# A change to a kernel

A Trainium2 kernel in Tile. Each change is traced through the code before it is run; then its result is given, and at the end why.

## The inputs

From the reference program:

~~~python
D_MODEL = 1024
BATCH = 1
SEQ = 512
DEPTH = 2
N_ATT_HEADS = 8
HEAD_DIM = 64
ATT_W = N_ATT_HEADS * HEAD_DIM
N_IDX_HEADS = 4
IDX_DIM = HEAD_DIM
INDEX_TOPK_MAX = 256
Q_BLOCK = 128
D_SSM = D_MODEL
SSM_HEAD_DIM = 64
N_SSM_HEADS = D_SSM // SSM_HEAD_DIM
N_GROUPS = 2
D_STATE = 128
CONV_K = 4
CHUNK = 128
CONV_CH = D_SSM + 2 * N_GROUPS * D_STATE
ROPE_THETA = 10000.0
EPS = 1e-6
NEG = -1e30
IN_SIZES = (ATT_W, HEAD_DIM, HEAD_DIM, ATT_W,
            N_IDX_HEADS * IDX_DIM, IDX_DIM, N_IDX_HEADS,
            D_SSM, CONV_CH, N_SSM_HEADS,
            D_MODEL, D_MODEL)
N_IN = sum(IN_SIZES)
kernel_name = 'hybrid_dsa_ssd_gated_merge_adaln'
_drawn_inputs = setup_inputs
def setup_inputs(seed: int = 0) -> dict:
    key = jax.random.key(seed)
    ks = jax.random.split(key, 16)
    f32 = jnp.float32
    x = jax.random.normal(ks[0], (BATCH, SEQ, D_MODEL), f32)
    c = jax.random.normal(ks[1], (BATCH, D_MODEL), f32)
    w_ada = jax.random.normal(ks[2], (DEPTH, D_MODEL, 3 * D_MODEL), f32) * (0.5 * D_MODEL ** -0.5)
    b_ada = jax.random.normal(ks[3], (DEPTH, 3 * D_MODEL), f32) * 0.02
    norm_g = 1.0 + 0.05 * jax.random.normal(ks[4], (DEPTH, D_MODEL), f32)
    w_in = jax.random.normal(ks[5], (DEPTH, D_MODEL, N_IN), f32) * D_MODEL ** -0.5
    conv_w = jax.random.normal(ks[6], (DEPTH, CONV_K, CONV_CH), f32) * CONV_K ** -0.5
    conv_b = jax.random.normal(ks[7], (DEPTH, CONV_CH), f32) * 0.02
    dt0 = jnp.exp(jax.random.uniform(ks[8], (DEPTH, N_SSM_HEADS), f32, math.log(1e-3), math.log(1e-1)))
    dt_bias = dt0 + jnp.log(-jnp.expm1(-dt0))
    a_log = jnp.log(jax.random.uniform(ks[9], (DEPTH, N_SSM_HEADS), f32, 1.0, 16.0))
    d_skip = 1.0 + 0.1 * jax.random.normal(ks[10], (DEPTH, N_SSM_HEADS), f32)
    ssm_norm_g = 1.0 + 0.05 * jax.random.normal(ks[11], (DEPTH, D_SSM), f32)
    w_branch_a = jax.random.normal(ks[12], (DEPTH, ATT_W, D_MODEL), f32) * ATT_W ** -0.5
    w_branch_s = jax.random.normal(ks[13], (DEPTH, D_SSM, D_MODEL), f32) * D_SSM ** -0.5
    w_out = jax.random.normal(ks[14], (DEPTH, D_MODEL, D_MODEL), f32) * D_MODEL ** -0.5
    final_g = 1.0 + 0.05 * jax.random.normal(ks[15], (D_MODEL,), f32)
    return {'x': x, 'c': c, 'w_ada': w_ada, 'b_ada': b_ada, 'norm_g': norm_g, 'w_in': w_in,
            'conv_w': conv_w, 'conv_b': conv_b, 'dt_bias': dt_bias, 'a_log': a_log, 'd_skip': d_skip,
            'ssm_norm_g': ssm_norm_g, 'w_branch_a': w_branch_a, 'w_branch_s': w_branch_s,
            'w_out': w_out, 'final_g': final_g}
def setup_inputs(seed=0):
    import zlib
    import numpy as np
    out = dict(_drawn_inputs(seed))
    spreads = {}
    factors = {'b_ada': 2.943, 'norm_g': 3.164, 'conv_b': 8.0, 'd_skip': 3.542, 'ssm_norm_g': 4.864}
    for name, (base, spread) in spreads.items():
        noise = np.random.default_rng([zlib.crc32(name.encode()), seed]).standard_normal(out[name].shape)
        drawn = base * np.exp(spread * noise) if base else spread * noise
        out[name] = __import__('jax').numpy.asarray(drawn.astype(out[name].dtype))
    for name, factor in factors.items():
        out[name] = (out[name] * factor).astype(out[name].dtype)
    return out
~~~

## The kernel

This version passes the check below. Parts that the changes do not touch are left out, as marked.

~~~python
from contextlib import ExitStack
import numpy as np
import concourse.bass as bass
import concourse.tile as tile
from concourse import mybir
from concourse._compat import with_exitstack
from concourse.masks import make_identity
F32 = mybir.dt.float32
F32R = mybir.dt.float32r
AF = mybir.ActivationFunctionType
OP = mybir.AluOpType
PSUM = bass.MemoryType.PSUM
DRAM = bass.MemoryType.DRAM
D, L, DEPTH = 1024, 512, 2
KT = D // 128
NB = L // 128
EPS = 1e-6
NEG = -1e30
GONE = -3e38
TOPK = 128
NKS = 468
LN_SET = "natural_log_exp_and_others"
EXP_SET = "exp_and_others"
SILU_SET = "silu_and_others"
P_NG, P_BA, P_CW, P_CB, P_SG, P_DS, P_DTB, P_AL = 0, 8, 32, 80, 92, 100, 108, 124
P_L = 140
P_FG = 2 * P_L
P_C = P_FG + 8
P_N = P_C + 8
NPRE = 1
CHAIN = 1
NOSYNC = mybir.DependencyInfo(mybir.DependencyClass.NoSync, mybir.DependencyReason.DATA)
MORDER = "p0 p1 N1 p2 y0 y1 p3 y2 p4 y3 p5 y4 p6 y5 p7 y6 y7 A a0 a1 a2 a3 a4 a5 a6 a7"
C_TRI, C_CAUS, C_COS, C_SIN = 0, 128, 256, 512
C_N = 768
W_PRIO = 2000
RAWB = 3
TMPB = 5
WB = 3
AHEAD = 4
E_PRIO = 300
ADA0 = lambda i: 1
ATT_PRIO = 2300
PT_PRIO = 0
MG_PRIO = 2300
OFIRST = 0
OSPLIT = 6
ADA1 = lambda i: i % 2
P_ACT = 2
ORDER = "s0 s1 s2 s3 b0 b1 b2 b3 x0 x1 x2 x3 x4 x5 x6 x7 I S z0 g0 z1 g1 z2 g2 z3 g3 N0 z4 g4 z5 g5 z6 g6 z7 g7"
R_INDEX = 1
R_TOPK_X = 0.1
R_TOPK_Z = 0.25
R_TOPK_S = 1
R_SSD = 1
R_ATT = 1
@with_exitstack
def trunk(ctx, tc, x, c, wk, wq, wt, wa, ada, pk, cst, out, dbg=lambda l, n, ap: None):
    nc = tc.nc
    pe, act, dve, pool, sp = nc.tensor, nc.scalar, nc.vector, nc.gpsimd, nc.sync
    def sbuf(name, bufs=1):
        return ctx.enter_context(tc.tile_pool(name=name, bufs=bufs))
    consts, slots, wp, tmp, small = (sbuf(n) for n in ("consts", "slots", "wp", "tmp", "small"))
    ps = ctx.enter_context(tc.tile_pool(name="ps", bufs=1, space=PSUM))
    dram = ctx.enter_context(tc.tile_pool(name="dr", bufs=1, space=DRAM))
    BUFS = {"mm": 3, "av": 1, "qk": 2, "tr": 2}
    def bank(tag, dt=F32):
        return ps.tile([128, 512], dt, name=tag, tag=tag, bufs=BUFS[tag])
    def scratch(dt=F32):
        return tmp.tile([128, 512], dt, name="tmp", tag="tmp", bufs=TMPB)
    def slot(tag, shape, dt):
        return slots.tile(shape, dt, name=tag, tag=tag)
    def sm(shape, name, bufs=1):
        return small.tile(shape, F32, name=name, tag=name, bufs=bufs)
    def raw(ap):
        return ap.bitcast(F32)
    prm = consts.tile([128, P_N], F32, name="prm")
    sp.dma_start(prm, pk)
    cb = slot("G1", [128, D], F32)
    cbs = dram.tile([1, D], F32, name="cbs")
    crow = slot("G2", [1, D], F32)
    sp.dma_start(crow, c)
    aw = [slot(t, [128, n, D], F32) for t, n in (("C", 4), ("S", 4), ("A", 4), ("D2", 2), ("B1", 2))]
    aws = [t[:, i] for t in aw for i in range(t.shape[1])]
    def load_ada(k):
        sp.dma_start(aws[2 * k], ada[0, k])
        sp.dma_start(aws[2 * k + 1], ada[0, 8 + k])
    for k in range(NPRE):
        load_ada(k)
    xt = slot("X", [128, KT, L], F32)
    for j in range(4):
        sp.dma_start(xt[:, 2 * j:2 * j + 2], x[:, 2 * j:2 * j + 2])
    ctab = consts.tile([128, 256], F32, name="ctab")
    idt = scratch()
    make_identity(nc, idt[:, :128])
    identr = consts.tile([128, 128], F32R, name="identr")
    dve.tensor_copy(identr, idt[:, :128])
    ident = raw(identr)
    ones = consts.tile([128, 128], F32, name="ones")
    dve.memset(ones, 1.0)
    epst = consts.tile([128, 1], F32, name="epst")
    dve.memset(epst, EPS)
    tri = ctab[:, C_TRI:C_TRI + 128]
    caus = ctab[:, C_CAUS:C_CAUS + 128]
    vz = [consts.tile([128, NB, 192], F32R, name=f"vz{i}") for i in range(2)]
    for t in vz:
        pool.memset(raw(t), 0.0)
    for i in range(2):
        p = bank("qk")
        pe.matmul(p, ones[:1], crow[:, i * 512:i * 512 + 512], start=True, stop=True)
        act.activation(cb[:, i * 512:i * 512 + 512], p, AF.Silu)
    pool.dma_start(cbs[:], cb[:1])
    def par(l, off, n=1):
        o = l * P_L + off
        return prm[:, o:o + n]
    mods = [consts.tile([128, 24], F32, name=f"mod{l}") for l in range(DEPTH)]
    gsc = [consts.tile([128, KT], F32, name=f"gsc{l}") for l in range(DEPTH)]
    cvh = [consts.tile([128, 60], F32, name=f"cvh{l}") for l in range(DEPTH)]
    for l in range(DEPTH):
        dve.tensor_scalar(cvh[l], par(l, P_CW, 60), 0.5, None, op0=OP.mult)
    tail = []
    def chain(ins):
        if CHAIN:
            if tail:
                tc.add_manual_dep(ins.ins, tail[-1].ins.name, NOSYNC)
            tail.append(ins)
    def ada_block(l, b, cb, w, link=lambda ins: None):
        m = mods[l][:, b:b + 1]
        link(dve.scalar_tensor_tensor(w, w, 1.0, cb, op0=OP.mult, op1=OP.mult, accum_out=m))
        link(dve.tensor_add(m, m, par(l, P_BA + b)))
        if 8 <= b < 16:
            j = b - 8
            link(dve.scalar_tensor_tensor(gsc[l][:, j:j + 1], m, 1.0, par(l, P_NG + j), op0=OP.add, op1=OP.mult))
    class W:
        def __init__(self):
            self.src, self.loaded, self.ready, self.cb = [], {}, {}, None
            self.late, self.extra, self.keep = 10 ** 9, None, {}
        def add(self, ap, n):
            self.src.append((ap, n, None))
            return len(self.src) - 1
        def add_ada(self, l, b):
            self.src.append((ada[l, b], 1024, (l, b)))
        def load(self, i):
            if i < len(self.src) and i not in self.loaded and (i < self.late or self.extra is not None):
                ap, n, _ = self.src[i]
                if i >= self.late and i % 2:
                    r = self.extra[i // 2 % 2]
                else:
                    r = wp.tile([128, 1024], F32, name="raw", tag="raw", bufs=RAWB)
                sp.dma_start(r[:, :n], ap)
                self.loaded[i] = r
        def split(self, i):
            if i in self.ready:
                return
            self.load(i)
            _, n, mod = self.src[i]
            r = self.loaded[i]
            if mod is not None:
                ada_block(*mod, self.cb, r)
                self.ready[i] = None
                return
            if i in self.keep:
                hi, lo = self.keep[i]
            else:
                hi = wp.tile([128, 1024], F32R, name="whi", tag="whi", bufs=WB)
                lo = wp.tile([128, 1024], F32R, name="wlo", tag="wlo", bufs=WB)
            with tc.high_priority(W_PRIO):
                act.copy(hi[:, :n], r[:, :n])
                dve.tensor_sub(lo[:, :n], r[:, :n], raw(hi[:, :n]))
            self.ready[i] = (hi, lo)
        def get(self, i):
            j, ahead = i, 0
            while j < len(self.src) and ahead < AHEAD:
                if self.src[j][2] is not None and self.cb is None or j >= self.late and self.extra is None:
                    break
                self.load(j)
                self.split(j)
                ahead += self.src[j][2] is None
                j += 1
            for k in range(j, j + (4 if i >= self.late else RAWB)):
                self.load(k)
            return self.ready[i]
    w = W()
    gens = []
    def tick():
        for g in list(gens):
            g[2] += g[1]
            while g[2] >= 1:
                g[2] -= 1
                try:
                    if next(g[0]) == "wait":
                        g[2] = 0
                        break
                except StopIteration:
                    gens.remove(g)
                    break
    def spawn(gen, rate=1.0):
        gens.append([gen, rate, 0.0])
    def rate(name, r):
        for g in gens:
            if g[0].__name__ == name:
                g[1] = r
    def finish(*names):
        live = [g for g in gens if not names or g[0].__name__ in names]
        while live:
            for g in list(live):
                try:
                    next(g[0])
                except StopIteration:
                    live.remove(g)
                    if g in gens:
                        gens.remove(g)
    def run(main):
        for _ in main:
            tick()
    def block(i, n, rh, rl, out, cols=slice(0, L), ks=None):
        hi, lo = w.get(i)
        for k in ks or range(n):
            h, lw = hi[:, k * 128:(k + 1) * 128], lo[:, k * 128:(k + 1) * 128]
            pe.matmul(out, h, rh[:, k, cols], start=k == 0, stop=False)
            pe.matmul(out, h, rl[:, k, cols], start=False, stop=False)
            pe.matmul(out, lw, rh[:, k, cols], start=False, stop=k == n - 1)
            if k % 2:
                yield
    def rstd_from(r, sums, count, newton, link=lambda ins: None):
        n = r.shape[-1]
        if newton:
            act.activation(r, sums, AF.Abs_reciprocal_sqrt, bias=epst, scale=1.0 / count)
        else:
            act.activation(r, sums, AF.Ln, bias=epst, scale=1.0 / count)
            act.activation(r, r, AF.Exp, scale=-0.5)
        if newton:
            v, t = scratch()[:, :n], scratch()[:, :n]
            link(dve.tensor_scalar(v, sums, 1.0 / count, EPS, op0=OP.mult, op1=OP.add))
            link(dve.scalar_tensor_tensor(t, v, -0.5, r, op0=OP.mult, op1=OP.mult))
            link(dve.tensor_mul(t, t, r))
            link(dve.scalar_tensor_tensor(r, t, 1.5, r, op0=OP.add, op1=OP.mult))
    def add_sq(acc, src, first):
        if first:
            act.activation(acc, src, AF.Square)
        else:
            s = scratch()[:, :src.shape[-1]]
            act.activation(s, src, AF.Square)
            dve.tensor_add(acc, acc, s)
    HALVES = (slice(0, 256), slice(256, 512))
    rst = consts.tile([128, L], F32, name="rst")
    sums = bank("av")
    acc = scratch()
    for k in range(KT):
        add_sq(acc, xt[:, k], k == 0)
    pe.matmul(sums, ones, acc, start=True, stop=True)
# ... lines 252 to 255 left out
    xsave = dram.tile([128, KT, L], F32, name="xsave")
    def make_h(l, k, cols, link=lambda ins: None):
        sh = mods[l][:, k:k + 1]
        h32 = scratch()[:, :cols.stop - cols.start]
        link(dve.scalar_tensor_tensor(h32, xt[:, k, cols], gsc[l][:, k:k + 1], rst[:, cols], op0=OP.mult, op1=OP.mult))
        act.activation(hh[:, k, cols], h32, AF.Identity, bias=sh)
        yield
        link(dve.scalar_tensor_tensor(hl[:, k, cols], h32, sh, raw(hh[:, k, cols]), op0=OP.add, op1=OP.subtract))
    hh = slot("H0", [128, KT, L], F32R)
    hl = slot("H1", [128, KT, L], F32R)
    for l in range(DEPTH):
        w.late = 10 ** 9
        ids_k, ids_q = [[], []], []
        for i in range(1 if l == 0 else 2):
            for j in range(4):
                ids_k[i].append(w.add(wk[l, j], 2 * NKS))
                if l == 0:
                    ids_q.append(w.add(wq[l, j], 1024))
        if l:
            ids_q = [w.add(wq[l, j], 1024) for j in range(4)]
        base = {"b": 0, "x": 4, "s": 12, "z": 16, "g": 24}
        ids_x = {t: w.add(wt[l, base[t[0]] + int(t[1]) * (2 if t[0] == "g" else 1)], 1024)
                 for t in ORDER.split() if t[0] in base}
        late = [(0, b) for b in range(16, 24)] + [(1, b) for b in range(16)] if l == 0 else [(1, b) for b in range(16, 24)]
        nadd = [0]
        ADA = (ADA0, ADA1)
        def add(ap, n):
            i = w.add(ap, n)
            nadd[0] += 1
            for _ in range(min(ADA[l](nadd[0] - 1), len(late))):
                w.add_ada(*late.pop(0))
            return i
# ... lines 288 to 298 left out
        if l == 0:
            for k in range(KT):
                if k >= NPRE:
                    load_ada(k)
                if k % 2 == 0:
                    for i in (ids_k[0][k // 2], ids_q[k // 2]):
                        if i < RAWB:
                            w.load(i)
            sp.dma_start(ctab, cst[:, :256])
        accK = [bank("qk"), bank("qk"), bank("mm"), bank("mm")]
        def tok_section(parts, blocks, pre):
            for j in range(4):
                got = []
                for s in range(2):
                    k = 2 * j + s
                    pre(k)
                    for i, (ids, n, acc) in enumerate(parts):
                        if s == 0:
                            got.append(w.get(ids[j]))
                        a, b = (t[:, s * n:(s + 1) * n] for t in got[i])
                        for t in blocks:
                            ts = slice(t * 128, (t + 1) * 128)
                            pe.matmul(acc[t][:, :n], hh[:, k, ts], a, start=k == 0, stop=False)
                            pe.matmul(acc[t][:, :n], hh[:, k, ts], b, start=False, stop=False)
                            pe.matmul(acc[t][:, :n], hl[:, k, ts], a, start=False, stop=k == KT - 1)
                    yield
        def pre0(k):
            h = make_h(0, k, slice(0, L), chain)
            next(h)
            if NPRE <= k + 1 < KT:
                ada_block(0, k + 1, cb, aws[2 * k + 2], chain)
            for _ in h:
                pass
            if NPRE <= k + 1 < KT:
                ada_block(0, 9 + k, cb, aws[2 * k + 3], chain)
        if l == 0:
            accQ = [bank("tr"), bank("tr"), bank("av"), bank("mm")]
            run(tok_section([(ids_k[0], NKS, accK), (ids_q, 512, accQ)], range(NB), pre0))
        else:
            run(tok_section([(ids_k[0], NKS, accK)], (0, 1), lambda k: None))
            run(tok_section([(ids_k[1], NKS, accK)], (2, 3), lambda k: None))
        sp.dma_start(rtab, cst[:, 256:])
        wis = sm([128, NB, 4], "wis")
        dtr = sm([128, NB, 16], "dtr")
        QI = slot("D2", [128, 4, L], F32R)
        KI = slot("KI", [128, 2, L], F32R)
        KK = slot("KK", [128, 2, L], F32R)
        QS = slot("A", [128, 8, L], F32R)
        SS = slot("B1", [128, 2048], F32R)
        def rope(src, nh, t):
            u = src[:, :nh * 64].rearrange("p (h d) -> p h d", d=64)
            co = rtab[:, t * 64:(t + 1) * 64]
            si = rtab[:, 256 + t * 64:256 + (t + 1) * 64]
            r, t2 = scratch(), scratch()
            rv = r[:, :nh * 64].rearrange("p (h d) -> p h d", d=64)
            tv = t2[:, :nh * 64].rearrange("p (h d) -> p h d", d=64)
            dve.tensor_mul(rv, u, co[:, None, :].to_broadcast([128, nh, 64]))
            for s in range(2):
                dve.tensor_mul(tv[:, :, s * 32:s * 32 + 32], u[:, :, 32 - s * 32:64 - s * 32],
                               si[:, None, s * 32:s * 32 + 32].to_broadcast([128, nh, 32]))
            dve.tensor_add(r[:, :nh * 64], r[:, :nh * 64], t2[:, :nh * 64])
            return rv
        def rope_k_part(t):
            o = 1024 * (t % 2)
            sqi = SS[:, o:o + 512].rearrange("p (h e) -> p h e", e=128)
            sk = SS[:, o + 512:o + 1024].rearrange("p (h e) -> p h e", e=256)
            a = accK[t]
            act.copy(vz[0][:, t, 64:128], a[:, 384:448])
            dve.tensor_sub(vz[1][:, t, 64:128], a[:, 384:448], raw(vz[0][:, t, 64:128]))
            act.mul(wis[:, t], a[:, 448:452], 0.5)
            dve.tensor_add(dtr[:, t], a[:, 452:468], par(l, P_DTB, 16))
            r = rope(a, 6, t)
            act.copy(sqi[:, :, :64], r[:, :4])
            act.copy(sk[:, :, :128].rearrange("p h (u d) -> p h u d", u=2),
                     r[:, 4:6, None, :].to_broadcast([128, 2, 2, 64]))
            dve.tensor_sub(sqi[:, :, 64:], r[:, :4], raw(sqi[:, :, :64]))
# ... lines 375 to 377 left out
        def turn_k(t):
            ts = slice(t * 128, (t + 1) * 128)
            o = 1024 * (t % 2)
            for g in range(0 if t else 1, 2):
# ... lines 382 to 389 left out
                else:
                    act.copy(QI[:, :, ts], pv)
        def rope_k():
            for t in range(NB):
                rope_k_part(t)
                if t:
                    turn_k(t - 1)
                yield
            turn_k(NB - 1)
        def rope_q():
            for t in range(NB):
                o = 1024 * (t % 2)
                sq = SS[:, o:o + 1024].rearrange("p (h e) -> p h e", e=128)
                ts = slice(t * 128, (t + 1) * 128)
                r = rope(accQ[t], 8, t)
                act.copy(sq[:, :, :64], r)
                dve.tensor_sub(sq[:, :, 64:], r, raw(sq[:, :, :64]))
                yield
                for g in range(2):
                    p = bank("qk", F32R)
                    for h in range(4):
                        pe.transpose(p[:, h * 128:(h + 1) * 128], sq[:, 4 * g + h], identr)
                    act.copy(QS[:, 4 * g:4 * g + 4, ts], raw(p).rearrange("p (h q) -> p h q", h=4))
        dt = sm([128, NB, 16], "dt")
        acs = sm([128, NB, 16], "acs")
        dtd = sm([128, NB, 16], "dtd")
        cd = sm([128, NB, 16], "cd")
        AD = dram.tile([64, 128], F32, name="AD", tag="AD")
        def dt_chain():
            s0 = scratch()
            ab, e, u, ln, adt = (s0[:, 64 * i:64 * i + 64].rearrange("p (c h) -> p c h", c=NB) for i in range(5))
            ea = s0[:, 320:336]
            act.activation(ab, dtr, AF.Abs)
            act.activation(e, ab, AF.Exp, scale=-1.0)
            act.activation(ea, par(l, P_AL, 16), AF.Exp)
            dve.tensor_scalar(u, e, 1.0, None, op0=OP.add)
            act.activation(ln, u, AF.Ln)
            dve.scalar_tensor_tensor(e, u, -1.0, e, op0=OP.add, op1=OP.subtract)
            dve.reciprocal(u, u)
            dve.tensor_mul(e, e, u)
            dve.tensor_sub(ln, ln, e)
            dve.scalar_tensor_tensor(dt, dtr, 0.0, ln, op0=OP.max, op1=OP.add)
            dve.scalar_tensor_tensor(adt, dt, -1.0, ea[:, None, :].to_broadcast([128, NB, 16]),
                                     op0=OP.mult, op1=OP.mult)
            f = adt.rearrange("p c h -> p (c h)")
            p = bank("av")
            pe.matmul(p[:64, :128], f, tri, start=True, stop=True)
            at = s0[:64, 384:512]
            act.copy(at, p[:64, :128])
            pool.dma_start(AD[:], at)
            al = bank("av")
            pe.matmul(al[:, :64], ones, f, start=True, stop=True)
            pe.transpose(al[:, 64:128], at, ident[:64, :64])
            dve.tensor_copy(acs.rearrange("p c h -> p (c h)"), al[:, 64:128])
            act.activation(cd.rearrange("p c h -> p (c h)"), al[:, :64], AF.Exp)
            dve.tensor_sub(dtd.rearrange("p c h -> p (c h)"), al[:, :64],
                           acs.rearrange("p c h -> p (c h)"))
            act.activation(dtd, dtd, AF.Exp)
            dve.tensor_mul(dtd, dtd, dt)
        if l:
            accQ = [bank("tr"), bank("tr"), bank("av"), bank("mm")]
            spawn(rope_k(), 1)
            run(tok_section([(ids_q, 512, accQ)], range(NB), lambda k: None))
            finish()
        else:
            for _ in rope_k():
                pass
        for _ in rope_q():
            pass
        dt_chain()
        dbg(l, "hh", hh)
        dbg(l, "hl", hl)
        dbg(l, "QI", QI[:, :, 128:])
        dbg(l, "KI", KI)
        dbg(l, "KK", KK)
        dbg(l, "QS", QS)
        dbg(l, "vz0", vz[0])
        dbg(l, "vz1", vz[1])
        dbg(l, "dt", dt)
        dbg(l, "acs", acs)
        BC = slot("G1", [128, 4, L], F32)
        sg = slot("G2", [128, 4, L], F32)
        XS = slot("C", [128, KT, L], F32)
        IX = slot("B2", [128, 1152], F32)
# ... lines 474 to 476 left out
        def view(b):
            return IX[:, place[b]:place[b] + 128 * (b + 1)]
# ... lines 479 to 496 left out
        def topk():
            for b in range(1, NB):
# ... lines 499 to 501 left out
                for i in range(TOPK // 8):
# ... lines 503 to 505 left out
                    if i % 2:
                        yield
                dve.tensor_scalar(sc, sc, GONE, NEG, op0=OP.not_equal, op1=OP.mult)
                dve.tensor_tensor(sc[:, b * 128:], sc[:, b * 128:], caus, op=OP.min)
                biases[b] = sc
                yield
        cwl = cvh[l]
        def half_silu(dst, t, c):
            act.activation(t, c, AF.Tanh)
            dve.scalar_tensor_tensor(dst, t, 1.0, c, op0=OP.add, op1=OP.mult)
        accs = {}
        gsave = dram.tile([KT, 128, L], F32, name="gsave", tag="gsave")
        def conv_block(t, j):
            p = bank("mm")
            yield from block(ids_x[t], KT, hh, hl, p)
            dst = BC[:, j] if j < 4 else XS[:, j - 4]
            cw = lambda i: cwl[:, 4 * j + i:4 * j + i + 1]
            cc = scratch()
            with tc.high_priority(E_PRIO):
                act.activation(cc, p, AF.Identity, bias=cwl[:, 48 + j:49 + j], scale=cw(3))
                for i in range(1, 4):
                    dve.scalar_tensor_tensor(cc[:, i:], p[:, :L - i], cw(3 - i), cc[:, i:],
                                             op0=OP.mult, op1=OP.add)
            half_silu(dst, scratch(), cc)
        def sg_block(t, j):
            p = bank("mm")
            yield from block(ids_x[t], KT, hh, hl, p)
            th = scratch()
            act.activation(th, p, AF.Tanh, scale=0.5)
            dve.scalar_tensor_tensor(sg[:, j], th, 1.0, p, op0=OP.add, op1=OP.mult)
        def gate_block(t, j):
            p = bank("mm")
            yield from block(ids_x[t], KT, hh, hl, p)
            th = scratch()
            act.activation(th, p, AF.Tanh, scale=0.5)
            sp.dma_start(gsave[j], th)
        def z_block(t, j):
            p = bank("mm")
            yield from block(ids_x[t], KT, hh, hl, p)
            th = scratch()
            act.activation(th, p, AF.Tanh, scale=0.5)
            while ("y", j) not in ready:
                tick()
            dve.scalar_tensor_tensor(th, th, 1.0, p, op0=OP.add, op1=OP.mult)
            dve.scalar_tensor_tensor(XS[:, j], XS[:, j], 0.5, th, op0=OP.mult, op1=OP.mult)
            if j % 4 == 0:
                accs[j // 4] = rst
            add_sq(accs[j // 4], XS[:, j], j % 4 == 0)
        def main_x():
            for t in ORDER.split():
                if t == "I":
                    finish("index")
                    if True:
                        w.cb = slot("KI", [128, D], F32)
                        a = cbs[:]
                        pool.dma_start(w.cb, bass.AP(tensor=a.tensor, offset=a.offset, ap=[[0, 128], [1, D]]))
                elif t == "S":
                    spawn(ssd(), R_SSD)
                    rate("topk", R_TOPK_Z)
                elif t[0] == "N":
                    group_norm(int(t[1]))
                else:
                    j = int(t[1])
                    if t[0] in "bx":
                        yield from conv_block(t, j + (4 if t[0] == "x" else 0))
                    else:
                        yield from {"s": sg_block, "g": gate_block, "z": z_block}[t[0]](t, j)
                    ready.add(t)
        def index():
            yield from scores(1)
            yield from scores(2)
            yield from scores(3)
        def ssd():
            S = slot("S", [128, 5120], F32)
# ... lines 580 to 583 left out
            pv = S[:, 4608:4992].rearrange("p (c h d) -> p c h d", c=3, h=2)
            def fetch(kt):
                a = AD[:]
                pool.dma_start(abs_[kt % 2].rearrange("p c h l -> p c (h l)"),
                               bass.AP(tensor=a.tensor, offset=a.offset + 256 * kt,
                                       ap=[[0, 128], [2048, NB], [1, 256]]))
# ... lines 590 to 604 left out
            for kt in range(KT):
# ... lines 606 to 619 left out
                dve.tensor_mul(xdd4[:, :3], t4[:, :3], dtd[:, :3, h2, None].to_broadcast([128, 3, 2, 64]))
                dve.tensor_mul(xd4, t4, dt[:, :, h2, None].to_broadcast([128, NB, 2, 64]))
                act.activation(cs_, ab[:, 1:], AF.Exp)
                for i in range(NB):
                    for h in range(2):
                        dve.tensor_scalar(ab[:, i, h], ab[:, i, h], acs[:, i, 2 * kt + h:2 * kt + h + 1], 0.0,
                                          op0=OP.subtract, op1=OP.min)
                act.activation(ab, ab, AF.Exp)
                pool.tensor_tensor(cs_, cs_, BC[:, 2 + g, 128:].rearrange("p (c l) -> p c l", c=3)[:, :, None, :]
                                   .to_broadcast([128, 3, 2, 128]), op=OP.mult)
                yield
                s = bank("qk")
                for i in range(3):
                    pe.matmul(s[:, i * 128:(i + 1) * 128], bt[:, g, i], xdd[:, i * 128:(i + 1) * 128],
# ... lines 634 to 636 left out
                for i in range(1, 3):
                    for h in range(2):
                        dve.scalar_tensor_tensor(pv[:, i, h], pv[:, i - 1, h], cd[:, i, 2 * kt + h:2 * kt + h + 1],
                                                 s4[:, i, h], op0=OP.mult, op1=OP.add)
                dve.tensor_mul(ab, ab, cbm[:, g, :, None, :].to_broadcast([128, NB, 2, 128]))
                yield
                y = bank("av")
                for i in range(NB):
                    for h in range(2):
# ... lines 646 to 654 left out
        def group_norm(g):
            yl.append(slot("G1" if g else "D2", [128, 4, L], F32R))
            s = bank("qk")
            pe.matmul(s, ones, accs[g], start=True, stop=True)
            r = scratch()
            rstd_from(r, s, D // 2, False)
            for i in range(4):
                k = 4 * g + i
                t = scratch()
                dve.scalar_tensor_tensor(t, XS[:, k], par(l, P_SG + k), r, op0=OP.mult, op1=OP.mult)
                act.copy(yh[:, k], t)
                dve.tensor_sub(yl[g][:, i], t, raw(yh[:, k]))
        class Two:
            def __init__(self, parts):
                self.parts = parts
            def __getitem__(self, key):
                k = key[1]
                return self.parts[k // 4][:, k % 4, key[2]]
        spawn(index(), R_INDEX)
        spawn(topk(), R_TOPK_X)
        run(main_x())
        finish("ssd")
        dbg(l, "Y", XS)
        PT = slot("B1", [128, 4, L], F32R)
        def attention():
            PP = slot("S", [128, 8, L], F32)
            units = 0
            for b in range(NB):
                while b and b not in biases:
                    yield "wait"
                n = 128 * (b + 1)
                bias = biases[b] if b else caus
                av = bank("av")
                mx = sm([128, 8], "mx", 2)
                sums_ = sm([128, 8], "sm", 2)
                for par_ in range(2):
                    for i in range(4):
                        h = 2 * i + par_
                        e = 4 * par_ + i
                        p = bank("qk")
                        qb = QS[:, h, b * 128:n]
                        pe.matmul(p[:, :n], qb, KK[:, 0, :n], start=True, stop=False)
                        pe.matmul(p[:, :n], qb, KK[:, 1, :n], start=False, stop=True)
                        with tc.high_priority(ATT_PRIO):
                            dve.tensor_tensor_reduce(PP[:, e, :n], bias, p[:, :n], -0.125, -GONE, OP.add, OP.min,
                                                     mx[:, e:e + 1])
                        act.activation(PP[:, e, :n], PP[:, e, :n], AF.Exp, bias=mx[:, e:e + 1], scale=-1.0,
                                       accum_out=sums_[:, e:e + 1])
                        if i % 2:
                            yield
                    es = slice(4 * par_, 4 * par_ + 4)
                    dve.reciprocal(sums_[:, es], sums_[:, es])
                    for e in range(4 * par_, 4 * par_ + 4):
                        if e % 4 < P_ACT:
                            act.activation(PP[:, e, :n], PP[:, e, :n], AF.Copy, scale=sums_[:, e:e + 1])
                        else:
                            dve.tensor_scalar(PP[:, e, :n], PP[:, e, :n], sums_[:, e:e + 1], None, op0=OP.mult)
                    yield
                steps = [(p_, s) for p_ in range(2) for s in range(b + 1)]
                for idx, (p_, s) in enumerate(steps):
                    t = bank("tr")
                    for i in range(4):
                        pe.transpose(t[:, i * 128:(i + 1) * 128], PP[:, 4 * p_ + i, s * 128:(s + 1) * 128], ident)
                    u = 2 * (units % 2)
                    units += 1
                    with tc.high_priority(PT_PRIO):
                        act.copy(PT[:, u], t)
                        dve.tensor_sub(PT[:, u + 1], t, raw(PT[:, u]))
                    o = 64 * (1 - p_)
                    vh, vl = vz[0][:, s, o:o + 128], vz[1][:, s, o:o + 128]
                    pe.matmul(av, vh, PT[:, u], start=idx == 0, stop=False)
                    pe.matmul(av, vh, PT[:, u + 1], start=False, stop=False)
                    pe.matmul(av, vl, PT[:, u], start=False, stop=idx == len(steps) - 1)
                    yield
                ot = scratch()
                ov = ot.rearrange("p (i q) -> p i q", i=4)
                cols = slice(b * 128, n)
                dve.scalar_tensor_tensor(ov, av.rearrange("p (i q) -> p i q", i=4), 0.5, sg[:, :, cols],
                                         op0=OP.mult, op1=OP.mult)
                act.copy(QS[:, :4, cols], ov)
                dve.tensor_sub(QS[:, 4:, cols], ov, raw(QS[:, :4, cols]))
                yield
        MS = slot("C", [128, KT, L], F32)
# ... lines 738 to 791 left out
        w.keep[ids_o[7]] = (wo[2][:, 0], wo[2][:, 1])
# ... lines 793 to 828 left out
    def rows(a):
        return a.reshape(a.shape[0] // 128, 128, *a.shape[1:])
    def tblocks(wm):
        k, n = wm.shape
        return wm.reshape(k // 128, 128, n // 128, 128).transpose(2, 1, 0, 3).reshape(n // 128, 128, k)
# ... lines 834 to 876 left out
def kernel(**inputs):
# ... lines 878 to 881 left out
    args = [nc.dram_tensor(k, a.shape, mybir.dt.from_np(a.dtype), kind="ExternalInput").ap()
            for k, a in arrays.items()]
    args.append(nc.dram_tensor("out", (128, KT, L), F32, kind="ExternalOutput").ap())
# ... lines 885 to 890 left out
~~~

## The check

Each version is built for the chip and then run in the instruction-level simulator with its race detector on. The run must end, and the outputs must be finite and agree with the reference within bounds. A version can fail by a data race, a semaphore race, a deadlock, NaN or inf, wrong values, a read of memory that it has not written, or a refusal by the build. The simulator fills memory that was never written with NaN and refuses most reads of bytes that still belong to an earlier tile. Tile gives a tile its slot at its first write; tiles of one tag take their slots in the order in which the code first writes them, while other ready work may be reordered; a deadlock over slots is found when the kernel is built. The race detector takes semaphore waits and drains, with what follows from them, as order. Queue order serves between TensorE's matmuls and transposes, except in the row-tile case below; on another engine it does not order a compute instruction's write after an earlier compute instruction's read, whatever the distance. It also counts as data races, when nothing orders them, two engines on one PSUM bank and 32-partition quadrant, reads included; two matmuls from different row tiles of one tiling mode into one bank and quadrant; and two Pool instructions in which different Q7 cores both read or both write the same 16 partitions, the cores being counted from each operand's start partition. A wait on an engine's compute instruction covers its earlier compute instructions. Most reads of SBUF or PSUM bytes last written under another tensor's name are refused, padding included.

## Change 1, to the kernel above

~~~diff
--- before.py
+++ after.py
@@ -27,10 +27,15 @@
 P_FG = 2 * P_L
 P_C = P_FG + 8
 P_N = P_C + 8
+BK = "qk qk mm mm"
+BQ = "tr tr av mm"
 NPRE = 1
+LAG = 5
+QW_PRIO = 2000
+DTL = 1
 CHAIN = 1
 NOSYNC = mybir.DependencyInfo(mybir.DependencyClass.NoSync, mybir.DependencyReason.DATA)
-MORDER = "p0 p1 N1 p2 y0 y1 p3 y2 p4 y3 p5 y4 p6 y5 p7 y6 y7 A a0 a1 a2 a3 a4 a5 a6 a7"
+MORDER = "p0 p1 N1 p2 y0 y1 p3 y2 p4 y3 p5 y4 p6 y5 A p7 a0 a1 y6 a2 a3 a4 y7 a5 a6 a7"
 C_TRI, C_CAUS, C_COS, C_SIN = 0, 128, 256, 512
 C_N = 768
 W_PRIO = 2000
@@ -47,13 +52,17 @@
 OSPLIT = 6
 ADA1 = lambda i: i % 2
 P_ACT = 2
-ORDER = "s0 s1 s2 s3 b0 b1 b2 b3 x0 x1 x2 x3 x4 x5 x6 x7 I S z0 g0 z1 g1 z2 g2 z3 g3 N0 z4 g4 z5 g5 z6 g6 z7 g7"
+ORDER = "s0 s1 s2 s3 T b0 b1 b2 b3 x0 x1 x2 x3 x4 x5 x6 x7 I S z0 g0 z1 g1 z2 g2 z3 g3 N0 z4 g4 z5 g5 z6 g6 z7 g7"
 R_INDEX = 1
 R_TOPK_X = 0.1
 R_TOPK_Z = 0.25
 R_TOPK_S = 1
 R_SSD = 1
-R_ATT = 1
+R_ATT = 1.1
+PACK = 1
+D_ACT = 8
+PRELOAD = (0, 1)
+ARS_SET = "abs_reciprocal_sqrt_and_small"
 @with_exitstack
 def trunk(ctx, tc, x, c, wk, wq, wt, wa, ada, pk, cst, out, dbg=lambda l, n, ap: None):
     nc = tc.nc
@@ -83,8 +92,8 @@
     aw = [slot(t, [128, n, D], F32) for t, n in (("C", 4), ("S", 4), ("A", 4), ("D2", 2), ("B1", 2))]
     aws = [t[:, i] for t in aw for i in range(t.shape[1])]
     def load_ada(k):
+        sp.dma_start(aws[2 * k + 1], ada[0, 8 + k])
         sp.dma_start(aws[2 * k], ada[0, k])
-        sp.dma_start(aws[2 * k + 1], ada[0, 8 + k])
     for k in range(NPRE):
         load_ada(k)
     xt = slot("X", [128, KT, L], F32)
@@ -115,9 +124,9 @@
         return prm[:, o:o + n]
     mods = [consts.tile([128, 24], F32, name=f"mod{l}") for l in range(DEPTH)]
     gsc = [consts.tile([128, KT], F32, name=f"gsc{l}") for l in range(DEPTH)]
-    cvh = [consts.tile([128, 60], F32, name=f"cvh{l}") for l in range(DEPTH)]
+    gb = [consts.tile([128, KT], F32, name=f"gb{l}") for l in range(DEPTH)]
     for l in range(DEPTH):
-        dve.tensor_scalar(cvh[l], par(l, P_CW, 60), 0.5, None, op0=OP.mult)
+        dve.scalar_tensor_tensor(gb[l], par(l, P_BA + 8, 8), 1.0, par(l, P_NG, 8), op0=OP.add, op1=OP.mult)
     tail = []
     def chain(ins):
         if CHAIN:
@@ -127,14 +136,15 @@
     def ada_block(l, b, cb, w, link=lambda ins: None):
         m = mods[l][:, b:b + 1]
         link(dve.scalar_tensor_tensor(w, w, 1.0, cb, op0=OP.mult, op1=OP.mult, accum_out=m))
-        link(dve.tensor_add(m, m, par(l, P_BA + b)))
         if 8 <= b < 16:
             j = b - 8
-            link(dve.scalar_tensor_tensor(gsc[l][:, j:j + 1], m, 1.0, par(l, P_NG + j), op0=OP.add, op1=OP.mult))
+            act.activation(gsc[l][:, j:j + 1], m, AF.Identity, scale=par(l, P_NG + j), bias=gb[l][:, j:j + 1])
+        else:
+            act.activation(m, m, AF.Identity, bias=par(l, P_BA + b))
     class W:
         def __init__(self):
             self.src, self.loaded, self.ready, self.cb = [], {}, {}, None
-            self.late, self.extra, self.keep = 10 ** 9, None, {}
+            self.late, self.extra, self.keep, self.slow = 10 ** 9, None, {}, set()
         def add(self, ap, n):
             self.src.append((ap, n, None))
             return len(self.src) - 1
@@ -164,7 +174,7 @@
             else:
                 hi = wp.tile([128, 1024], F32R, name="whi", tag="whi", bufs=WB)
                 lo = wp.tile([128, 1024], F32R, name="wlo", tag="wlo", bufs=WB)
-            with tc.high_priority(W_PRIO):
+            with tc.high_priority(QW_PRIO if i in self.slow else W_PRIO):
                 act.copy(hi[:, :n], r[:, :n])
                 dve.tensor_sub(lo[:, :n], r[:, :n], raw(hi[:, :n]))
             self.ready[i] = (hi, lo)
@@ -224,16 +234,20 @@
                 yield
     def rstd_from(r, sums, count, newton, link=lambda ins: None):
         n = r.shape[-1]
+        pre = None
+        if PRELOAD[not newton]:
+            pre = tc.keep_in_program_order(act.preload_act_table_set(ARS_SET if newton else LN_SET))
         if newton:
-            act.activation(r, sums, AF.Abs_reciprocal_sqrt, bias=epst, scale=1.0 / count)
+            first = act.activation(r, sums, AF.Abs_reciprocal_sqrt, bias=epst, scale=1.0 / count)
         else:
-            act.activation(r, sums, AF.Ln, bias=epst, scale=1.0 / count)
+            first = act.activation(r, sums, AF.Ln, bias=epst, scale=1.0 / count)
             act.activation(r, r, AF.Exp, scale=-0.5)
+        if pre is not None:
+            tc.add_manual_dep(first.ins, pre.ins.name, NOSYNC)
         if newton:
-            v, t = scratch()[:, :n], scratch()[:, :n]
-            link(dve.tensor_scalar(v, sums, 1.0 / count, EPS, op0=OP.mult, op1=OP.add))
-            link(dve.scalar_tensor_tensor(t, v, -0.5, r, op0=OP.mult, op1=OP.mult))
-            link(dve.tensor_mul(t, t, r))
+            t = scratch()[:, :n]
+            link(dve.scalar_tensor_tensor(t, sums, count * EPS, r, op0=OP.add, op1=OP.mult))
+            link(dve.scalar_tensor_tensor(t, t, -0.5 / count, r, op0=OP.mult, op1=OP.mult))
             link(dve.scalar_tensor_tensor(r, t, 1.5, r, op0=OP.add, op1=OP.mult))
     def add_sq(acc, src, first):
         if first:
@@ -271,6 +285,7 @@
                 ids_k[i].append(w.add(wk[l, j], 2 * NKS))
                 if l == 0:
                     ids_q.append(w.add(wq[l, j], 1024))
+                    w.slow.add(ids_q[-1])
         if l:
             ids_q = [w.add(wq[l, j], 1024) for j in range(4)]
         base = {"b": 0, "x": 4, "s": 12, "z": 16, "g": 24}
@@ -305,38 +320,42 @@
                         if i < RAWB:
                             w.load(i)
             sp.dma_start(ctab, cst[:, :256])
-        accK = [bank("qk"), bank("qk"), bank("mm"), bank("mm")]
+        accK = [bank(t) for t in BK.split()]
         def tok_section(parts, blocks, pre):
-            for j in range(4):
-                got = []
-                for s in range(2):
-                    k = 2 * j + s
-                    pre(k)
-                    for i, (ids, n, acc) in enumerate(parts):
-                        if s == 0:
-                            got.append(w.get(ids[j]))
-                        a, b = (t[:, s * n:(s + 1) * n] for t in got[i])
-                        for t in blocks:
-                            ts = slice(t * 128, (t + 1) * 128)
-                            pe.matmul(acc[t][:, :n], hh[:, k, ts], a, start=k == 0, stop=False)
-                            pe.matmul(acc[t][:, :n], hh[:, k, ts], b, start=False, stop=False)
-                            pe.matmul(acc[t][:, :n], hl[:, k, ts], a, start=False, stop=k == KT - 1)
-                    yield
+            got = {}
+            for step in range(KT + max(p[3] for p in parts)):
+                if step < KT:
+                    pre(step)
+                for i, (ids, n, acc, lag) in enumerate(parts):
+                    k = step - lag
+                    if not 0 <= k < KT:
+                        continue
+                    if k % 2 == 0:
+                        got[i] = w.get(ids[k // 2])
+                    a, b = (t[:, k % 2 * n:(k % 2 + 1) * n] for t in got[i])
+                    for t in blocks:
+                        ts = slice(t * 128, (t + 1) * 128)
+                        pe.matmul(acc[t][:, :n], hh[:, k, ts], a, start=k == 0, stop=False)
+                        pe.matmul(acc[t][:, :n], hh[:, k, ts], b, start=False, stop=False)
+                        pe.matmul(acc[t][:, :n], hl[:, k, ts], a, start=False, stop=k == KT - 1)
+                yield
         def pre0(k):
             h = make_h(0, k, slice(0, L), chain)
             next(h)
             if NPRE <= k + 1 < KT:
-                ada_block(0, k + 1, cb, aws[2 * k + 2], chain)
+                ada_block(0, 9 + k, cb, aws[2 * k + 3], chain)
             for _ in h:
                 pass
             if NPRE <= k + 1 < KT:
-                ada_block(0, 9 + k, cb, aws[2 * k + 3], chain)
+                ada_block(0, k + 1, cb, aws[2 * k + 2], chain)
         if l == 0:
-            accQ = [bank("tr"), bank("tr"), bank("av"), bank("mm")]
-            run(tok_section([(ids_k[0], NKS, accK), (ids_q, 512, accQ)], range(NB), pre0))
+            accQ = [bank(t) for t in BQ.split()]
+            rest = tok_section([(ids_k[0], NKS, accK, 0), (ids_q, 512, accQ, LAG)], range(NB), pre0)
+            for _ in range(KT):
+                next(rest)
         else:
-            run(tok_section([(ids_k[0], NKS, accK)], (0, 1), lambda k: None))
-            run(tok_section([(ids_k[1], NKS, accK)], (2, 3), lambda k: None))
+            run(tok_section([(ids_k[0], NKS, accK, 0)], (0, 1), lambda k: None))
+            run(tok_section([(ids_k[1], NKS, accK, 0)], (2, 3), lambda k: None))
         sp.dma_start(rtab, cst[:, 256:])
         wis = sm([128, NB, 4], "wis")
         dtr = sm([128, NB, 16], "dtr")
@@ -412,6 +431,7 @@
                     act.copy(QS[:, 4 * g:4 * g + 4, ts], raw(p).rearrange("p (h q) -> p h q", h=4))
         dt = sm([128, NB, 16], "dt")
         acs = sm([128, NB, 16], "acs")
+        nacs = sm([128, NB, 16], "nacs")
         dtd = sm([128, NB, 16], "dtd")
         cd = sm([128, NB, 16], "cd")
         AD = dram.tile([64, 128], F32, name="AD", tag="AD")
@@ -441,22 +461,22 @@
             pe.matmul(al[:, :64], ones, f, start=True, stop=True)
             pe.transpose(al[:, 64:128], at, ident[:64, :64])
             dve.tensor_copy(acs.rearrange("p c h -> p (c h)"), al[:, 64:128])
+            dve.tensor_scalar(nacs, acs, -1.0, None, op0=OP.mult)
             act.activation(cd.rearrange("p c h -> p (c h)"), al[:, :64], AF.Exp)
             dve.tensor_sub(dtd.rearrange("p c h -> p (c h)"), al[:, :64],
                            acs.rearrange("p c h -> p (c h)"))
             act.activation(dtd, dtd, AF.Exp)
             dve.tensor_mul(dtd, dtd, dt)
         if l:
-            accQ = [bank("tr"), bank("tr"), bank("av"), bank("mm")]
-            spawn(rope_k(), 1)
-            run(tok_section([(ids_q, 512, accQ)], range(NB), lambda k: None))
-            finish()
-        else:
-            for _ in rope_k():
-                pass
+            accQ = [bank(t) for t in BQ.split()]
+            rest = tok_section([(ids_q, 512, accQ, 0)], range(NB), lambda k: None)
+        spawn(rope_k(), 1)
+        run(rest)
+        finish()
         for _ in rope_q():
             pass
-        dt_chain()
+        if not DTL:
+            dt_chain()
         dbg(l, "hh", hh)
         dbg(l, "hl", hl)
         dbg(l, "QI", QI[:, :, 128:])
@@ -509,10 +529,7 @@
                 dve.tensor_tensor(sc[:, b * 128:], sc[:, b * 128:], caus, op=OP.min)
                 biases[b] = sc
                 yield
-        cwl = cvh[l]
-        def half_silu(dst, t, c):
-            act.activation(t, c, AF.Tanh)
-            dve.scalar_tensor_tensor(dst, t, 1.0, c, op0=OP.add, op1=OP.mult)
+        cwl = par(l, P_CW, 60)
         accs = {}
         gsave = dram.tile([KT, 128, L], F32, name="gsave", tag="gsave")
         def conv_block(t, j):
@@ -526,13 +543,11 @@
                 for i in range(1, 4):
                     dve.scalar_tensor_tensor(cc[:, i:], p[:, :L - i], cw(3 - i), cc[:, i:],
                                              op0=OP.mult, op1=OP.add)
-            half_silu(dst, scratch(), cc)
+            act.activation(dst, cc, AF.Silu)
         def sg_block(t, j):
             p = bank("mm")
             yield from block(ids_x[t], KT, hh, hl, p)
-            th = scratch()
-            act.activation(th, p, AF.Tanh, scale=0.5)
-            dve.scalar_tensor_tensor(sg[:, j], th, 1.0, p, op0=OP.add, op1=OP.mult)
+            act.activation(sg[:, j], p, AF.Silu)
         def gate_block(t, j):
             p = bank("mm")
             yield from block(ids_x[t], KT, hh, hl, p)
@@ -562,6 +577,10 @@
                 elif t == "S":
                     spawn(ssd(), R_SSD)
                     rate("topk", R_TOPK_Z)
+                elif t == "T":
+                    if DTL:
+                        finish("rope_q")
+                        dt_chain()
                 elif t[0] == "N":
                     group_norm(int(t[1]))
                 else:
@@ -622,9 +641,15 @@
                 act.activation(cs_, ab[:, 1:], AF.Exp)
                 for i in range(NB):
                     for h in range(2):
-                        dve.tensor_scalar(ab[:, i, h], ab[:, i, h], acs[:, i, 2 * kt + h:2 * kt + h + 1], 0.0,
-                                          op0=OP.subtract, op1=OP.min)
-                act.activation(ab, ab, AF.Exp)
+                        j = 2 * kt + h
+                        if 2 * i + h < D_ACT:
+                            act.activation(ab[:, i, h], ab[:, i, h], AF.Exp, bias=nacs[:, i, j:j + 1])
+                        else:
+                            dve.tensor_scalar(ab[:, i, h], ab[:, i, h], acs[:, i, j:j + 1], 0.0,
+                                              op0=OP.subtract, op1=OP.min)
+                if D_ACT < 8:
+                    f = ab.rearrange("p c h l -> p (c h) l")[:, D_ACT:]
+                    act.activation(f, f, AF.Exp)
                 pool.tensor_tensor(cs_, cs_, BC[:, 2 + g, 128:].rearrange("p (c l) -> p c l", c=3)[:, :, None, :]
                                    .to_broadcast([128, 3, 2, 128]), op=OP.mult)
                 yield
@@ -638,7 +663,8 @@
                     for h in range(2):
                         dve.scalar_tensor_tensor(pv[:, i, h], pv[:, i - 1, h], cd[:, i, 2 * kt + h:2 * kt + h + 1],
                                                  s4[:, i, h], op0=OP.mult, op1=OP.add)
-                dve.tensor_mul(ab, ab, cbm[:, g, :, None, :].to_broadcast([128, NB, 2, 128]))
+                for h in range(2):
+                    dve.scalar_tensor_tensor(ab[:, :, h], ab[:, :, h], 1.0, cbm[:, g], op0=OP.min, op1=OP.mult)
                 yield
                 y = bank("av")
                 for i in range(NB):
@@ -688,19 +714,22 @@
                 mx = sm([128, 8], "mx", 2)
                 sums_ = sm([128, 8], "sm", 2)
                 for par_ in range(2):
-                    for i in range(4):
-                        h = 2 * i + par_
-                        e = 4 * par_ + i
-                        p = bank("qk")
-                        qb = QS[:, h, b * 128:n]
-                        pe.matmul(p[:, :n], qb, KK[:, 0, :n], start=True, stop=False)
-                        pe.matmul(p[:, :n], qb, KK[:, 1, :n], start=False, stop=True)
-                        with tc.high_priority(ATT_PRIO):
-                            dve.tensor_tensor_reduce(PP[:, e, :n], bias, p[:, :n], -0.125, -GONE, OP.add, OP.min,
-                                                     mx[:, e:e + 1])
-                        act.activation(PP[:, e, :n], PP[:, e, :n], AF.Exp, bias=mx[:, e:e + 1], scale=-1.0,
-                                       accum_out=sums_[:, e:e + 1])
-                        if i % 2:
+                    per = min(512 // n, PACK)
+                    for i0 in range(0, 4, per):
+                        pp = bank("qk")
+                        outs = [pp[:, i * n:(i + 1) * n] for i in range(per)]
+                        for i, p in enumerate(outs):
+                            qb = QS[:, 2 * (i0 + i) + par_, b * 128:n]
+                            pe.matmul(p, qb, KK[:, 0, :n], start=True, stop=False)
+                            pe.matmul(p, qb, KK[:, 1, :n], start=False, stop=True)
+                        for i, p in enumerate(outs):
+                            e = 4 * par_ + i0 + i
+                            with tc.high_priority(ATT_PRIO):
+                                dve.tensor_tensor_reduce(PP[:, e, :n], bias, p, -0.125, -GONE, OP.add, OP.min,
+                                                         mx[:, e:e + 1])
+                            act.activation(PP[:, e, :n], PP[:, e, :n], AF.Exp, bias=mx[:, e:e + 1], scale=-1.0,
+                                           accum_out=sums_[:, e:e + 1])
+                        if (i0 + per) % 2 == 0:
                             yield
                     es = slice(4 * par_, 4 * par_ + 4)
                     dve.reciprocal(sums_[:, es], sums_[:, es])
@@ -729,8 +758,7 @@
                 ot = scratch()
                 ov = ot.rearrange("p (i q) -> p i q", i=4)
                 cols = slice(b * 128, n)
-                dve.scalar_tensor_tensor(ov, av.rearrange("p (i q) -> p i q", i=4), 0.5, sg[:, :, cols],
-                                         op0=OP.mult, op1=OP.mult)
+                dve.tensor_mul(ov, av.rearrange("p (i q) -> p i q", i=4), sg[:, :, cols])
                 act.copy(QS[:, :4, cols], ov)
                 dve.tensor_sub(QS[:, 4:, cols], ov, raw(QS[:, :4, cols]))
                 yield
~~~

### Trace

1. Hunks in order.
- Constants: `BK`, `BQ` repeat the old tags; `LAG` 5, `QW_PRIO` 2000, `DTL` 1; `MORDER` moves `A` before `p7`, `y6`, `y7`.
- `ORDER` gains `T`; `R_ATT` 1.1, `PACK` 1, `D_ACT` 8, `PRELOAD`.
- `load_ada`: the two DMAs swap.
- `cvh` goes, `gb` [128, 8] comes.
- `ada_block`: bias steps move to ScalarE (`mods`, `gsc`).
- `W.slow`: priority of the whi/wlo split.
- `rstd_from`: table preload, shorter Newton step.
- `w.slow.add` for the layer-0 Q weights.
- `tok_section`: a lag per part; `pre0` swaps its blocks; layer 0 stops after 8 steps.
- `nacs` tile and its write; `rope_k` runs beside `rest`; `dt_chain` moves to `T`.
- `half_silu` and `sg_block` become `AF.Silu`.
- `ssd`: Exp with bias `nacs`; the clamp moves behind the Exp.
- `attention`: regrouped loop on `qk`; the 0.5 on `av` goes.

2. `gsc`. Old: (m + b + 1)·ng. New: m·ng + gb with gb = (b + 1)·ng, from `par(l, P_BA + 8, 8)` and `par(l, P_NG, 8)`. The two are equal. `gb` is written right after `prm` is loaded, before any `ada_block`. Columns 8 to 15 of `mods` now lack the bias; the printed readers are `mods[l][:, k:k + 1]` with k below 8. Scale and bias as [128, 1] SBUF pointers are legal for an ACTIVATE.

3. `pre0(k)` pairs block `9 + k` with `aws[2k+3]`, loaded from `ada[0, 8 + (k+1)]`, and block `k + 1` with `aws[2k+2]`, loaded from `ada[0, k+1]`. At k = 6 these are blocks 15 and 7 in `aws[15]`, `aws[14]`. Both are traced before `make_h(0, k+1)`. The chain links only VectorE instructions forward in trace order, so it forms no cycle.

4. Newton: t = (sums + count·EPS)·r, then t·(−0.5/count)·r = −0.5·v·r², then r = (t + 1.5)·r. This is the old formula with one scratch fewer. `PRELOAD[not newton]` is 1 only for the Ln path in `group_norm`. The Trainium skill does not say what `keep_in_program_order` returns or orders; this stays an open, unranked risk.

5. Does the lag deadlock the three whi/wlo slots? Layer-0 ids alternate k0, q0, k1, q1, k2, q2, k3, q3 = 0 to 7 and are first written in that order. K reads id 0 in steps 0–1, id 2 in 2–3, id 4 in 4–5, id 6 in 6–7. Q reads id 1 in steps 5–6, id 3 in 7–8, id 5 in 9–10, id 7 in 11–12. In strict trace order: ids 0, 1, 2 take the slots; id 3 follows id 0, id 4 follows id 2, id 5 follows id 4. Id 6 then needs id 1 freed, whose last reader (Q, k = 1) is traced after the K matmuls of step 6. Those Q matmuls need only `hh[:, 1]`, `hl[:, 1]`, id 1 and `accQ`, and no manual edge ties them to K. `accQ` has its banks: `tr` 2 of 2, `av` once `sums` is read, `mm` the third of 3. They are ready work and may be reordered, so id 1 frees and id 6 gets its slot. Id 7 follows id 6 or id 3. No cycle.

6. Flags: each part has `start=k == 0` and `stop=k == KT - 1` on its own k, and each of the eight accumulators owns a bank. `got[i]` is set at even k before the odd k uses it. `next(rest)` eight times covers steps 0–7, so K is complete before `rope_k_part(0)` reads `accK[0]`. `run(rest)` gives steps 8–12, five ticks: four yields and the final `turn_k(3)`. Q ends before `rope_q`. The banks of `turn_k` are left out.

7. `dt_chain` at `T`. `finish("rope_q")` finds no live generator and returns. `dt`, `acs`, `nacs`, `dtd`, `cd`, `AD` are written after `s3`; their printed readers are in `ssd`, spawned at `S`, later in `ORDER`. The `dbg` calls are the empty lambda. `nacs` is written whole from `acs` after its `tensor_copy`. Its two `av` tiles follow `accQ[2]`, released by `rope_q`; what `scores` holds at that point is left out.

8. Silu factors. Conv, old: weights halved, (tanh(c/2) + 1)·c/2 = silu(c); new: full weights from `par(l, P_CW, 60)` (48 taps, 12 biases) and `AF.Silu`. Gate, old: `sg` = 2·silu with 0.5 on `av`; new: silu with a plain product, one PSUM input. Both agree.

9. Attention with `PACK` 1: `per` = 1 for n = 128 to 512, head `2*i0 + par_`, e = `4*par_ + i0`, yields at i0 = 1, 3. This is the old loop. The effect of `MORDER` lies in the loop that builds `ids_m` and in `main_m`, which are left out; each `y` still precedes the `a` of its index.

10. The SSD decay. `AD` row (c, h) holds the running sum of `adt` over 128 tokens. `fetch` broadcasts it to all partitions, so `ab[p, i, h, l]` = acs at token l. With `D_ACT` 8, `2*i + h` runs 0 to 7, always below 8: every slice takes `act.activation(ab, ab, AF.Exp, bias=nacs)`, and the `subtract, min 0.0` branch is dead. The argument is acs[l] − acs[p], over all 128 × 128 pairs. It is antisymmetric, so one triangle is positive, up to the whole decay of a chunk.

11. Can it pass 88.7, where fp32 exp overflows? `adt` = −dt·exp(a_log), with exp(a_log) uniform in 1 to 16. h has scale about 3.2 to 3.6 (norm_g × 3.164, times 1 + scale), and `w_in` keeps variance, so the raw dt has a spread near 3.4. With `dt_bias` between −6.9 and −2.3, softplus averages roughly 0.04 to 0.6. A middling head, dt 0.2 and A 8, gives 0.2 × 8 × 127 ≈ 200; a strong one, 0.5 and 14, about 900. Among 16 heads and 4 chunks many exceed 88.7. The Exp therefore writes +inf into `ab` in layer 0, on every schedule. The old code capped the argument at 0 first.

12. What follows the inf? `scalar_tensor_tensor(ab, ab, 1.0, cbm, op0=min, op1=mult)` gives min(inf, 1) = 1 times a finite `cbm`, the value the old code had there, so no NaN arises and the output can stay finite. Shapes match: `ab[:, :, h]` and `cbm[:, g]` are both [128, 4, 128]. `cs_` reads `ab[:, 1:]` before the overwrite, now on the same engine; Tile tracks that write after read on the tile and emits the wait. The inf still stands in SBUF between the ScalarE write and the VectorE read.

13. Weighing. The slot order, flags, moved reads and algebra close. One fault is certain from the printed lines and the input ranges: +inf written to `ab` by the unclamped Exp in the first `ssd`, and the check counts inf on the way. Below it rank the preload call and the new `MORDER`, which the printed lines cannot decide. The version would pass only if the inf were tolerated until the `min` removes it. The forecast is a failure by inf on the way.

Verdict before the run: it produces NaN or inf (chance of passing: 36 in 100).

### Result

The version produced NaN or inf.

~~~text
NonfiniteError: dt.float32@S_1435_set+256:[[5120, 128], [1, 128]]_acted has 464 nonfinite elements, 2.83203125%
~~~

## Trying a fix

Steps 10, 11 and 13 found this fault. The 464 nonfinite elements, 2.83203125% of `[[5120, 128], [1, 128]]`, are one 128 by 128 slice of the `S` tile. A repair must cap the argument before Exp; a Relu with bias `acs` does so on ScalarE.

~~~diff
--- before.py
+++ after.py
@@ -644,5 +644,6 @@
                         j = 2 * kt + h
                         if 2 * i + h < D_ACT:
-                            act.activation(ab[:, i, h], ab[:, i, h], AF.Exp, bias=nacs[:, i, j:j + 1])
+                            act.activation(ab[:, i, h], ab[:, i, h], AF.Relu, bias=acs[:, i, j:j + 1], scale=-1.0)
+                            act.activation(ab[:, i, h], ab[:, i, h], AF.Exp, scale=-1.0)
                         else:
                             dve.tensor_scalar(ab[:, i, h], ab[:, i, h], acs[:, i, j:j + 1], 0.0,
~~~

Relu gives max(acs[p] − acs[l], 0), and Exp with scale −1 gives exp(min(acs[l] − acs[p], 0)), never above 1 apart from table error. The later `min` stays harmless. No tile or byte is added; `nacs` is left written but unread. The new dependence between the two activations lies on one tile, which Tile tracks. Remaining risks are faults hidden behind this one: the `LN_SET` preload in `group_norm` and the new `MORDER`. Chance of passing: 84 in 100.

The patched version passed the check.

The run confirms that the cap before the Exp cures the fault, and that no other fault of the change stops the check; it was not run on a chip. The 464 nonfinite elements are not a whole slice, as the text before the run has it: they lie within one 128 by 128 slice of 16384 elements, of which they are 2.83203125%. No order beyond the data's own is added. The fold of bias and Exp into one ScalarE instruction is given up, so each slice takes two. `nacs` has no printed reader left, and `op0=OP.min` is now redundant. `D_ACT = 0`, with VectorE's `subtract, min`, is another place to mend.

## Why change 1 failed

The deciding rule comes from the check and its message: a nonfinite activation result is refused at once, before the later `op0=OP.min` with 1.0 runs. The original kernel was protected by `op0=OP.subtract, op1=OP.min` against 0.0 ahead of the Exp.

On a chip likely only the checker objects, since the next printed reader of `ab` caps it at 1 before the product. This is not run.

The trace in hindsight. Steps 10 and 11 decided it, and they hold: the dead clamp branch, then arguments near 203 and 889 against 88.7.

The first result settles the doubt of steps 12 and 13: the inf is refused at the Exp and is not tolerated until the `min`. The patched version keeps `LAG`, `MORDER`, `PRELOAD` and the moved `dt_chain`, and it passed. Step 5's lag therefore gives no slot deadlock, and the preload call of step 4 and the new `MORDER` of step 9, the risks ranked below the fault, do not fail this check.

Step 10 rested on the left-out definition of `ab`, and step 11 on estimated spreads. Steps 6, 7 and 9 left `turn_k`, `scores` and `main_m` open; the pass bears out their conclusions without showing those lines. The message does not name the layer of step 13's "first `ssd`".

To carry over. When a change moves a clamp from before an Exp to after it, bound the Exp argument over every element computed, including the triangle that is capped or masked later, using the real input scales. An argument above about 88.7 overflows fp32, and the check stops at that instruction.
